# A change to a kernel

A Trainium2 kernel in raw Bass. Each change is traced through the code before it is run; then its result is given, and at the end why.

## The inputs

From the reference program:

~~~python
D_MODEL = 1024
BATCH = 1
SEQ = 512
DEPTH = 1
DEC_BATCH = 8
DEC_SEQ = 4
PAST_LEN = 4096
PAGE_SIZE = 128
N_META = 16
D_CONF = D_MODEL
CONF_K = 31
D_INNER = 2 * D_MODEL
SSM_HEAD_DIM = 64
SSM_HEADS = D_INNER // SSM_HEAD_DIM
SSM_GROUPS = 8
SSM_STATE = 128
SSM_K = 4
CONV_DIM = D_INNER + 2 * SSM_GROUPS * SSM_STATE
SSD_CHUNK = 128
SSM_NORM_GROUPS = SSM_GROUPS
N_GATES = 2
N_IN = 2 * D_CONF + D_INNER + CONV_DIM + SSM_HEADS + N_GATES * D_MODEL
N_EXPERT_GROUPS = 4
EXPERTS_PER_GROUP = 8
N_EXPERTS = N_EXPERT_GROUPS * EXPERTS_PER_GROUP
TOP_K_INNER = 2
D_EXPERT = D_MODEL // 4
EPS = 1e-6
kernel_name = "hybrid_conformer_ssd_hmoe_step"
~~~

The reference program's inputs, by name, type and shape:

~~~text
x_prompt: float32 [1, 512, 1024]
x_sample: float32 [8, 4, 1024]
state_conf_conv: float32 [1, 8, 30, 1024]
state_ssm_conv: float32 [1, 8, 3, 4096]
state_ssm: float32 [1, 8, 32, 64, 128]
meta_tokens: float32 [16, 1024]
norm_mix_w: float32 [1, 1024]
w_in: float32 [1, 1024, 10272]
conf_dw_w: float32 [1, 31, 1024]
conf_dw_b: float32 [1, 1024]
conf_ln_g: float32 [1, 1024]
conf_ln_b: float32 [1, 1024]
conf_out_w: float32 [1, 1024, 1024]
conf_out_b: float32 [1, 1024]
ssm_conv_w: float32 [1, 4, 4096]
ssm_conv_b: float32 [1, 4096]
dt_bias: float32 [1, 32]
a_log: float32 [1, 32]
d_skip: float32 [1, 32]
ssm_norm_w: float32 [1, 2048]
ssm_out_w: float32 [1, 2048, 1024]
gate_b: float32 [1, 2048]
w_o: float32 [1, 1024, 1024]
norm_ffn_w: float32 [1, 1024]
router_group_w: float32 [1, 1024, 4]
router_group_b: float32 [1, 4]
router_expert_w: float32 [1, 1024, 32]
router_expert_b: float32 [1, 32]
exp_w1: float32 [1, 32, 1024, 256]
exp_w3: float32 [1, 32, 1024, 256]
exp_w2: float32 [1, 32, 256, 1024]
norm_final_w: float32 [1024]
~~~

## The kernel

This version passes the check below. Parts that the changes do not touch are left out, as marked.

~~~python
from contextlib import ExitStack, contextmanager
import concourse.bass as bass
from concourse import mybir
F32 = mybir.dt.float32
F32R = mybir.dt.float32r
U32 = mybir.dt.uint32
ALU = mybir.AluOpType
ACT = mybir.ActivationFunctionType
AX_X = mybir.AxisListType.X
P = 128
D = 1024
KD = D // P
NSAMP, TSAMP = 8, 4
META, SEQ = 16, 512
SAMP = NSAMP * TSAMP
PROMPT = META + SEQ
T = SAMP + PROMPT
CK, SK = 31, 4
G = 8
HG = 4
NH = G * HG
HD = 64
N = 128
DI = 2 * D
EPS = 1e-6
CHUNK = 128
CHUNKS = [(0, SAMP), (SAMP, META)] + [(SAMP + META + CHUNK * i, CHUNK) for i in range(SEQ // CHUNK)]
ORDER = [1, 2, 3, 4, 5, 0]
# ... lines 29 to 31 left out
R_CW, R_CB, R_LG, R_LB, R_OB, R_NMIX = 0, CK, CK + 1, CK + 2, CK + 3, CK + 4
R_X, R_BC = CK + 5, CK + 15
R_NW = CK + 25
R_GB = CK + 27
R_DS = CK + 29
NR = CK + 31
UO = 208
USPLIT = 512 - UO
RING = 2
# ... lines 41 to 49 stand in the diff
    def link(self, ins):
        ins.then_inc(self.sem, 1)
        self.n += 1
        self.eng.wait_ge(self.sem, self.base + self.n)
# ... lines 54 to 68 left out
def trunk(nc, A, O, keep):
    cs = keep["cs"]
    ident, ones = keep["ident"], keep["ones"]
    w_in = A["w_in"][0]
    with ExitStack() as ctx:
        def sb(name, shape, dt=F32):
            return ctx.enter_context(nc.sbuf_tensor(name, shape, dt))
        sem = ctx.enter_context(semaphores(nc))
# ... lines 77 to 85 left out
        h0 = scr[:, 0:2048].rearrange("p (i b n) -> p i b n", i=2, b=NSAMP)
        h0T = scr[:, 2048:4096].rearrange("p (i b m) -> p i b m", i=2, b=NSAMP)
        Bblk = scr[0:SAMP, 4096:5120].rearrange("p (b n) -> p b n", b=NSAMP)
        stage = sb("stage", [P, 3 * D + KD * NH])
# ... lines 90 to 95 left out
        gc = sb("gc", [P, NR])
        U = sb("U", [P, P])
        SL = sb("SL", [P, P])
        Ub = sb("Ub", [SAMP, SAMP])
        SLb = sb("SLb", [SAMP, SAMP])
# ... lines 101 to 106 left out
        aa = sb("aa", [P, 6, NH])
        tail = sb("tail", [P, 6, NH])
# ... lines 109 to 112 left out
        cv = sb("cv", [P, 4, T])
        th = sb("th", [P, 2, T])
        a_p = sb("a_p", [P, CK - 1 + PROMPT])
        a_s = sb("a_s", [P, NSAMP, CK - 1 + TSAMP])
        cacc = sb("cacc", [P, T])
# ... lines 118 to 135 stand in the diff
        pk = sb("pk", [P, 4, 27])
        pk_rows = sb("pk_rows", [27, 4, P])
# ... lines 138 to 151 stand in the diff
        s_zero, s_const, s_sq, s_var, s_sqrt, s_xs, s_fill, s_fillfree = map(
            sem, ("s_zero", "s_const", "s_sq", "s_var", "s_sqrt", "s_xs", "s_fill", "s_fillfree"))
        s_dtp, s_dte, s_dtl, s_a, s_tp, s_te, s_pro = map(
# ... lines 155 to 162 stand in the diff
        s_pk, s_out, s_outev = map(sem, ("s_pk", "s_out", "s_outev"))
        s_ident, s_ss, s_expA, s_stc, s_sts, s_g, s_gst = map(
            sem, ("s_ident", "s_ss", "s_expA", "s_stc", "s_sts", "s_g", "s_gst"))
        s_ds0, s_dsr, s_settled = sem("s_ds0"), sem("s_dsr"), sem("s_settled")
        c_dve, c_act, c_pool = map(sem, ("c_dve", "c_act", "c_pool"))
        block = ctx.enter_context(nc.Block())
        def settled(eng):
            eng.sem_inc(s_settled, 1)
# ... lines 171 to 182 left out
        def _(sp):
# ... lines 184 to 189 left out
            for i in range(2):
                dst = crow[R_X + 5 * i:R_X + 5 * i + 5, :].rearrange("r (g c) -> r g c", g=G)
                src = cw[:, 0:DI].rearrange("k (g i c) -> i k g c", i=2, g=G)[i]
                sp.dma_start(dst[0:SK], src).then_inc(s_crow, 16)
                src = cb[:, 0:DI].rearrange("k (g i c) -> i k g c", i=2, g=G)[i]
# ... lines 195 to 198 left out
                dst = crow[R_NW + i:R_NW + i + 1, :].rearrange("r (g c) -> r g c", g=G)
                src = A["ssm_norm_w"].rearrange("k (g i c) -> i k g c", i=2, g=G)[i]
# ... lines 201 to 203 left out
            def w_block(g, k):
# ... lines 205 to 207 left out
                src = w_in.rearrange("(k p) n -> p k n", p=P)[:, :, bass.ds(first, P)]
# ... lines 209 to 214 left out
            for t in range(2):
                src = A["state_conf_conv"][0].rearrange("(t b) r c -> t (b r) c", t=2)[t]
# ... lines 217 to 220 left out
            def states_in(g):
                sp.wait_ge(s_pro, 1)
                sp.wait_ge(s_st_h, 32 * g + 1)
# ... lines 224 to 229 stand in the diff
                for i in range(2):
                    sp.dma_start(dst[g, i], h0[:, i]).then_inc(s_st_h, 16)
# ... lines 232 to 250 left out
                sp.dma_start(keep["aconv"][g], aout[:, :]).then_inc(s_ast, 16)
            def blocks(g, ks):
                for k in ks:
                    low_done(sp, *((g, k - RING) if k >= RING else (g - 1, k - RING + BLOCKS)))
# ... lines 255 to 261 stand in the diff
                states_in(g)
                blocks(g, range(8, BLOCKS))
# ... lines 264 to 278 left out
            sp.wait_ge(s_st_pk, 96 * G + 1)
            sp.wait_ge(s_st_pa, 80 * G + 1)
            sp.wait_ge(s_st_hp, 16 * G + 1)
            sp.wait_ge(s_st_conf, 16)
# ... lines 283 to 289 stand in the diff
            for m in (U, SL, ones, Ub, SLb, Bm):
                pool.memset(m[:, :], 1.0).then_inc(s_zero, 1)
            pool.memset(ident[:, :], 0.0).then_inc(s_zero, 1)
# ... lines 293 to 305 left out
            mask(SLb3, ALU.is_ge, TSAMP - 1, [[TSAMP, NSAMP], [0, TSAMP]], -1)
            mask(Bm[:, :], ALU.is_ge, 0, [[-TSAMP, NSAMP]], 1)
# ... lines 308 to 313 stand in the diff
                pool.wait_ge(s_wh, BLOCKS * g + k + 1)
                settled(pool)
                low(pool, k).then_inc(s_wlp, 1)
# ... lines 317 to 367 stand in the diff
                        pool.wait_ge(s_y, 6 * g + j + 1)
                        settled(pool)
                        pool.tensor_tensor(hTd[:, :, :], hT[:, :, :], d4, ALU.mult).then_inc(s_hTd, 1)
# ... lines 371 to 381 stand in the diff
                        pool.tensor_copy(pk[:, :, 0:3], raw_p[:, :, PROMPT:PROMPT + 3]).then_inc(s_pk, 1)
                        for q in range(4):
                            pool.tensor_copy(pk[:, q, 3:27].rearrange("p (b r) -> p b r", b=NSAMP),
                                             raw_s[:, q, :, TSAMP:TSAMP + 3]).then_inc(s_pk, 1)
# ... lines 386 to 396 left out
        def u_cols(i, a, b):
            return pu[i % 2][:, UO + a:UO + b]
        @block.scalar
        def _(act):
# ... lines 401 to 412 left out
            def split(g, k):
                act.wait_ge(s_w[k % RING], BLOCKS // RING * 16 * g + 16 * (k // RING + 1))
                act.activation(wh[:, k % RING].rearrange("p k m -> p (k m)"),
                               ring[:, k % RING].rearrange("p k m -> p (k m)"), ACT.Copy).then_inc(s_wh, 1)
# ... lines 417 to 425 left out
            act.wait_ge(s_dtb, 32)
            act.activation(expA[:, :], expA[:, :], ACT.Exp).then_inc(s_expA, 1)
# ... lines 428 to 443 stand in the diff
                    if k + RING < BLOCKS or not is_last:
                        multiplied(act, g, k)
                        split(*split_next(g, k))
                def evac(r):
                    act.wait_ge(s_u, U0 + r + 2)
# ... lines 449 to 473 left out
                act.activation(zc[:, 0, :], u_cols(0, 0, T), ACT.Copy, scale=0.5).then_inc(s_ufree, 1)
                silu(3)
# ... lines 476 to 510 stand in the diff
                                   scale=0.5).then_inc(s_g, 1)
                    act.wait_ge(s_g, 2 * g + i + 2)
                    act.sem_inc(s_ufree, 1)
                    act.dma_start(keep["gates"][i, g], gbuf[:, :]).then_inc(s_gst, 16)
                def h0_copy(r):
# ... lines 516 to 532 stand in the diff
                act.activation(th[:, :, :], ybuf[:, :, :], ACT.Square).then_inc(s_sq2, 1)
                act.wait_ge(s_out, 2 * g + 2)
# ... lines 535 to 537 left out
                act.activation(pk_rows[:, :, :].rearrange("r q c -> r (q c)"), pC[0:27, :], ACT.Copy).then_inc(s_outev, 1)
                act.wait_ge(s_out, 2 * g + 2 + 1)
# ... lines 540 to 546 stand in the diff
                group(g)
            group(G - 1, is_last=True)
            act.wait_ge(s_gst, 32 * G + 1)
        @block.tensor
        def _(pe):
            fill_no = [0]
            def fill(parts):
                n = fill_no[0]
                bank = (pS, pT)[n % 2]
# ... lines 556 to 581 left out
            for ci, (c, S) in enumerate(CHUNKS):
                for j in range(KD):
                    for n, (x, w) in enumerate(((xh, wdh), (xl, wdh), (xh, wdl))):
                        last = pe.matmul(pC[0:S, NH * ci:NH * ci + NH], x[:, j, c:c + S], w[:, j, :],
                                         start=(j == 0 and n == 0), stop=(j == KD - 1 and n == 2))
# ... lines 587 to 601 stand in the diff
                    pe.wait_ge(s_ufree, U0 + max(r, 1))
                def block(k, halves=(0, 1)):
                    r = U_OF[k]
                    for h in halves:
# ... lines 606 to 613 left out
                        if h == 1:
                            last.then_inc(s_u, 1)
# ... lines 616 to 639 stand in the diff
                    c, S = CHUNKS[ci]
                    pe.wait_ge(s_W, 6 * g + j + 2)
                    pe.wait_ge(s_xtl, 6 * g + j + 2)
                    pe.wait_ge(s_y, 6 * g + j + 1)
                    pe.wait_ge(s_outev, 3 * g + 1)
# ... lines 645 to 651 stand in the diff
                            pe.matmul(pC[:, P * i:P * i + S], hT[:, 2 * i:2 * i + 2, :], cv[:, 3, c:c + S],
                                      start=True, stop=True)
                    if ci == 0:
                        pe.wait_ge(s_h0tev, 4 * g + 4)
                        for i in range(2):
                            for b in range(NSAMP):
                                last = pe.matmul(pC[:, P * i + TSAMP * b:P * i + TSAMP * b + TSAMP],
# ... lines 659 to 675 stand in the diff
                    pe.wait_ge(s_Bblk, g + 1)
                    if r < 2:
                        pe.wait_ge(s_h0tev, 4 * g + r + 3)
# ... lines 679 to 713 stand in the diff
                states_turned(3)
                stage2(5)
# ... lines 716 to 722 left out
                last.then_inc(s_out, 1)
                for i in range(2):
                    pe.transpose(pY[:, P * i:P * i + P], hT[:, 2 * i:2 * i + 2, :].rearrange("n h p -> n (h p)"), ident[:, :])
# ... lines 726 to 732 stand in the diff
                    last.then_inc(s_u, 1)
        @block.vector
        def _(dve):
# ... lines 736 to 784 left out
            for f in range(2):
                dve.wait_ge(s_fill, n + 1)
                dve.tensor_copy(stS[:, 16 * f:16 * f + 16, :],
# ... lines 788 to 794 stand in the diff
                last = dve.tensor_tensor(dtt[0:S, ci, :], pC[0:S, NH * ci:NH * ci + NH], dtb[0:S, :], ALU.add)
# ... lines 796 to 799 left out
            dve.wait_ge(s_expA, 1)
# ... lines 801 to 809 stand in the diff
                k.enter(g, DVE_STEPS)
                def split(kk):
                    dve.wait_ge(s_wh, BLOCKS * g + kk + 1)
                    low(dve, kk).then_inc(s_wld, 1)
                def conf_tap(j):
# ... lines 815 to 821 left out
                    if j == 0:
                        bias = gc[:, R_CB:R_CB + 1]
# ... lines 824 to 832 left out
                def ssm_conv(q):
# ... lines 834 to 839 left out
                    for j in range(SK):
                        wj = gc[:, r + j:r + j + 1]
                        i_s, i_p = raw_s[:, q, :, j:j + TSAMP], raw_p[:, q, j:j + PROMPT]
                        if j == 0:
                            bias = gc[:, r + SK:r + SK + 1]
# ... lines 845 to 853 left out
                def silu(q):
                    dve.wait_ge(s_thx, 4 * g + q + 1)
                    stt(cv[:, q, :], th[:, q % 2, :], 1.0, cv[:, q, :], ALU.add, ALU.mult).then_inc(s_cv, 1)
                def stage1(j):
# ... lines 858 to 869 stand in the diff
                    ci = ORDER[j]
                    c, S = CHUNKS[ci]
                    dve.wait_ge(s_pe2, 6 * g + j + 2)
                    yv = pY[:, 0:2 * P].rearrange("p (i t) -> p i t", i=2)[:, :, 0:S]
                    if ci == 1:
                        for i in range(2):
                            stt(ybuf[:, i, c:c + S], cv[:, i, c:c + S], gc[:, R_DS + i:R_DS + i + 1], yv[:, i, :])
                    else:
                        v = yi[:, :, 0:S]
                        k.link(dve.tensor_tensor(v, pC[:, 0:2 * P].rearrange("p (i t) -> p i t", i=2)[:, :, 0:S],
                                                 Ed[:, :, c:c + S], ALU.mult))
                        k.link(dve.tensor_tensor(v, v, yv, ALU.add))
                        for i in range(2):
                            last = stt(ybuf[:, i, c:c + S], cv[:, i, c:c + S], gc[:, R_DS + i:R_DS + i + 1],
                                       yi[:, i, 0:S])
                    st = pC[:, 2 * P:4 * P].rearrange("p (h q) -> p h q", h=HG)
                    if ci == 1:
                        last = dve.tensor_copy(hT[:, :, :], st)
                    elif ci > 1:
                        dve.wait_ge(s_hTd, 4 * g + j)
                        last = dve.tensor_tensor(hT[:, :, :], hTd[:, :, :], st, ALU.add)
                    last.then_inc(s_y, 1)
# ... lines 892 to 898 left out
                split(6)
                dve.wait_ge(s_ufree, U_TILES * g + 6 + 1)
# ... lines 901 to 906 stand in the diff
                dve.wait_ge(s_ga, 2 * g + 2)
                split(7)
                tap = iter(range(CK))
# ... lines 910 to 928 stand in the diff
                dve.wait_ge(s_y, 6 * g + 6 + 1)
                stt(ybuf[:, :, :], ybuf[:, :, :], 0.5, zc[:, :, :], ALU.mult, ALU.mult).then_inc(s_yz, 1)
                for r in range(4):
                    dve.wait_ge(s_hs, 4 * g + r + 2)
                    dve.wait_ge(s_h0t, 4 * g + 4)
                    for b in range(4):
# ... lines 935 to 951 stand in the diff
NT = len(OT)
ROW = [0] + [SAMP + P * t for t in range(NT - 1)]
NE, NGR, EPG, DE = 32, 4, 8, 256
SLOT = 128
PAIRS = 2 * (SAMP + SEQ)
NTILE = NE + (PAIRS - NE) // SLOT
# ... lines 958 to 960 left out
def mixer(nc, A, O, keep):
    cs, x1, ones = keep["cs"], keep["x1"], keep["ones"]
    with ExitStack() as ctx:
        def sb(name, shape, dt=F32):
            return ctx.enter_context(nc.sbuf_tensor(name, shape, dt))
        sem = ctx.enter_context(semaphores(nc))
# ... lines 967 to 994 left out
        c_dve = sem("m_dve")
# ... lines 996 to 998 left out
        def bank(h, t):
# ... lines 1000 to 1235 left out
    x1, ident, ones, pos, wgt = (keep[n] for n in ("x1", "ident", "ones", "pos", "wgt"))
    with ExitStack() as ctx:
        def sb(name, shape, dt=F32):
            return ctx.enter_context(nc.sbuf_tensor(name, shape, dt))
        sem = ctx.enter_context(semaphores(nc))
# ... lines 1241 to 1287 left out
        c_dve, c_pool = sem("r_dve"), sem("r_pool")
# ... lines 1289 to 1477 left out
    ident = keep["ident"]
    with ExitStack() as ctx:
        def sb(name, shape, dt=F32):
            return ctx.enter_context(nc.sbuf_tensor(name, shape, dt))
        sem = ctx.enter_context(semaphores(nc))
# ... lines 1483 to 1494 left out
        py = ctx.enter_context(nc.psum_tensor("ey", [P, 1024], F32))
# ... lines 1496 to 1499 left out
        s_yst = [sem(f"e_yst{b}") for b in range(2)]
        s_zero, s_xh, s_xl, s_h, s_th, s_s, s_act, s_at, s_ah, s_al, s_y, s_yev = map(sem, (
            "e_zero", "e_xh", "e_xl", "e_h", "e_th", "e_s", "e_act", "e_at", "e_ah", "e_al", "e_y", "e_yev"))
        s_wh, s_wl, s_w2h, s_w2l = map(sem, ("e_wh", "e_wl", "e_w2h", "e_w2l"))
# ... lines 1504 to 1636 left out
            def rows(i, b):
                c = act.value_load(keep["first"][0:1, bass.ds(i, 1)], min_val=0, max_val=PAIRS)
                act.wait_ge(s_h, finished(i - 2))
                act.activation(xh[:, b], xc[:, :, bass.ds(c, P)], ACT.Copy).then_inc(s_xh, 1)
# ... lines 1641 to 1687 left out
            def rows(i, b):
                c = dve.value_load(keep["first"][0:1, bass.ds(i, 1)], min_val=0, max_val=PAIRS)
                dve.wait_ge(s_xh, finished(i))
                dve.wait_ge(s_h, finished(i - 2))
                low(xl[:, b], xc[:, :, bass.ds(c, P)], xh[:, b]).then_inc(s_xl, 1)
# ... lines 1693 to 1715 left out
def finish(nc, A, O, keep):
    pos, wgt = keep["pos"], keep["wgt"]
    with ExitStack() as ctx:
        def sb(name, shape, dt=F32):
            return ctx.enter_context(nc.sbuf_tensor(name, shape, dt))
        sem = ctx.enter_context(semaphores(nc))
# ... lines 1722 to 1727 left out
        s_nf, s_x2, s_sum, s_var, s_sd, s_out, s_st = map(sem, ("f_nf", "f_x2", "f_sum", "f_var", "f_sd", "f_out", "f_st"))
        s_ye = [sem(f"f_ye{n}") for n in range(2 * NT)]
        s_x1, c_dve = [sem(f"f_x1{n}") for n in range(2)], sem("f_dve")
        block = ctx.enter_context(nc.Block())
        @block.sync
        def _(sp):
# ... lines 1734 to 1736 left out
            for t, (c, S) in enumerate(OT):
                sp.wait_ge(s_out, t + 1)
                dst = (O["y_sample"].rearrange("b t d -> (b t) d") if t == 0
# ... lines 1740 to 1799 left out
def program(nc, A, O):
    with ExitStack() as ctx:
        def sb(name, shape, dt=F32):
            return ctx.enter_context(nc.sbuf_tensor(name, shape, dt))
# ... lines 1804 to 1809 stand in the diff
                "ysc": nc.dram_tensor("slot_rows", (NTILE * SLOT, D), F32, kind="Internal").ap()}
        keep["ident"], keep["ones"], keep["rstd"] = sb("ident", [P, P]), sb("ones", [P, P]), sb("rstd", [P, 8])
# ... lines 1812 to 1814 left out
        with ExitStack() as outer:
            keep["x1"] = outer.enter_context(nc.sbuf_tensor("x1", [P, NT, D], F32))
            with nc.sbuf_tensor("cs", [P, KD, NR], F32) as keep["cs"], \
                    nc.sbuf_tensor("wraw", [P, 2, 2 * D], F32) as keep["wraw"]:
# ... lines 1819 to 1823 left out
def kernel(**inputs):
# ... lines 1825 to 1830 left out
    for name, value in inputs.items():
        a = _np.ascontiguousarray(value)
        arrays[f"in_{name}"] = a
        A[name] = nc.dram_tensor(f"in_{name}", a.shape, _mybir.dt.float32, kind="ExternalInput").ap()
    for name, shape in _OUTS:
        O[name] = nc.dram_tensor(f"out_{name}", shape, _mybir.dt.float32, kind="ExternalOutput").ap()
# ... lines 1837 to 1839 left out
~~~

## The check

Each version is built for the chip and then run in the instruction-level simulator with its race detector on. The run must end, and the outputs must be finite and agree with the reference within bounds. A version can fail by a data race, a semaphore race, a deadlock, NaN or inf, wrong values, a read of memory that it has not written, or a refusal by the build. The simulator fills memory that was never written with NaN and refuses most reads of bytes that still belong to an earlier tile.

## Change 1, to the kernel above

~~~diff
--- before.py
+++ after.py
@@ -41,9 +41,9 @@
 POOL_LOW = 6
 DVE_STEPS = 59
 N_CROW = 18
-U_TILES = 14
+U_TILES = 12
 BLOCKS = 10
-U_OF = [0, 1, 2, 3, 4, 5, 8, 9, 10, 11]
+U_OF = list(range(BLOCKS))
 class Steps:
     def __init__(self, eng, sem):
         self.eng, self.sem, self.base, self.n = eng, sem, 0, 0
@@ -118,18 +118,18 @@
         ybuf = sb("ybuf", [P, 2, T])
         zc = sb("zc", [P, 2, T])
         Ed = sb("Ed", [P, 2, T])
-        ab = sb("ab", [P, 6, HG * HD])
         ds0 = sb("ds0", [1, NH])
         dsrow = cv[0:1, :, :].rearrange("p q t -> p (q t)")[:, 0:DI]
         gbuf = sb("gbuf", [P, T])
-        aah, aal = sb("aah", [P, 6, NH], F32R), sb("aal", [P, 6, NH], F32R)
-        aUh, aUl = sb("aUh", [P, HG, P], F32R), sb("aUl", [P, HG, P], F32R)
-        SLr, SLbr = sb("SLr", [P, P], F32R), sb("SLbr", [SAMP, SAMP], F32R)
-        Lx = sb("Lx", [P, HG, P])
-        Tt = sb("Tt", [P, 4, P])
+        cums = sb("cums", [P, 6, NH])
+        gcum = sb("gcum", [P, 6, HG])
+        decT = sb("decT", [NH, 2, T])
+        cumB = stage[:, 0:HG * T].rearrange("p (h t) -> p h t", h=HG)
+        Lx = sb("Lx", [P, 2, HG, P])
+        Tt = sb("Tt", [P, 2, 4, P])
         cbm = sb("cbm", [P, P])
-        xdt = sb("xdt", [P, HG, HD])
-        xtl = sb("xtl", [P, HG, HD])
+        xdt = sb("xdt", [P, 2, HG, HD])
+        xtl = sb("xtl", [P, 2, HG, HD])
         hT = sb("hT", [P, HG, HD])
         hTd = sb("hTd", [P, HG, HD])
         yi = sb("yi", [P, 2, P])
@@ -138,14 +138,15 @@
         pa = sb("pa", [P, 62])
         pa_rows = sb("pa_rows", [62, P])
         hout = sb("hout", [P, 2, P])
-        xt = (Tt, Lx)
+        xt = (Tt[:, 0], Lx[:, 0])
         pu = [ctx.enter_context(nc.psum_tensor(f"pu{i}", [P, 1024], F32)) for i in range(2)]
         pS, pT, pC, pY = (ctx.enter_context(nc.psum_tensor(n, [P, 512], F32)) for n in ("pS", "pT", "pC", "pY"))
+        turn = (pT, pS)
         s_x, s_crow, s_conf, s_ssm, s_wdt, s_dtb = map(
             sem, ("s_x", "s_crow", "s_conf", "s_ssm", "s_wdt", "s_dtb"))
         s_w = [sem(f"s_w{i}") for i in range(RING)]
-        s_xt, s_xh, s_xl, s_wdh, s_wdl, s_wh, s_wlp, s_wld, s_ast, s_yst, s_slr, s_aah, s_wraw = map(
-            sem, ("s_xt", "s_xh", "s_xl", "s_wdh", "s_wdl", "s_wh", "s_wlp", "s_wld", "s_ast", "s_yst", "s_slr", "s_aah", "s_wraw"))
+        s_xt, s_xh, s_xl, s_wdh, s_wdl, s_wh, s_wlp, s_wld, s_ast, s_yst, s_wraw = map(
+            sem, ("s_xt", "s_xh", "s_xl", "s_wdh", "s_wdl", "s_wh", "s_wlp", "s_wld", "s_ast", "s_yst", "s_wraw"))
         s_h0 = sem("s_h0")
         s_st_conf, s_st_h, s_st_pk, s_st_pa, s_st_hp = map(
             sem, ("s_st_conf", "s_st_h", "s_st_pk", "s_st_pa", "s_st_hp"))
@@ -155,8 +156,10 @@
             sem, ("s_dtp", "s_dte", "s_dtl", "s_a", "s_tp", "s_te", "s_pro"))
         s_gc, s_u, s_ufree, s_raw, s_st, s_conv, s_thx, s_cv = map(
             sem, ("s_gc", "s_u", "s_ufree", "s_raw", "s_st", "s_conv", "s_thx", "s_cv"))
-        s_pre, s_ab, s_pe1, s_L, s_T, s_W, s_xtl, s_hTd, s_pe2, s_y = map(
-            sem, ("s_pre", "s_ab", "s_pe1", "s_L", "s_T", "s_W", "s_xtl", "s_hTd", "s_pe2", "s_y"))
+        s_cum, s_cumt, s_dect, s_decw, s_dec, s_gcb, s_R = map(
+            sem, ("s_cum", "s_cumt", "s_dect", "s_decw", "s_dec", "s_gcb", "s_R"))
+        s_pe1, s_L, s_T, s_W, s_xtl, s_hTd, s_pe2, s_y = map(
+            sem, ("s_pe1", "s_L", "s_T", "s_W", "s_xtl", "s_hTd", "s_pe2", "s_y"))
         s_ga, s_cconv, s_z, s_yz, s_sq2, s_rec, s_yn = map(
             sem, ("s_ga", "s_cconv", "s_z", "s_yz", "s_sq2", "s_rec", "s_yn"))
         s_h0t, s_h0tev, s_Bblk, s_hs, s_hnew = map(sem, ("s_h0t", "s_h0tev", "s_Bblk", "s_hs", "s_hnew"))
@@ -224,6 +227,19 @@
                 src = A["state_ssm"][0].rearrange("b (g i h) p n -> g i (h p) b n", i=2, h=2)
                 for i in range(2):
                     sp.dma_start(h0[:, i], src[g, i]).then_inc(s_h0, 16)
+            def decays_in(g):
+                if isinstance(g, int) and g == 0:
+                    sp.wait_ge(s_decw, 16)
+                else:
+                    sp.wait_ge(s_hnew, 4 * g + 1)
+                    sp.wait_ge(s_R, 6 * g)
+                    settled(sp)
+                rows = keep["decay"][0].rearrange("(g h) t -> g (h t)", g=G)[g]
+                sp.dma_start(stage[:, 0:HG * T], rows.partition_broadcast(P)).then_inc(s_dec, 16)
+                for h in range(2):
+                    for i in range(2):
+                        rows = keep["decay"][1].rearrange("(g i h) t -> g i h t", g=G, i=2)[g, i, h]
+                        sp.dma_start(Ed[HD * h:HD * h + HD, i, :], rows.partition_broadcast(HD)).then_inc(s_dec, 16)
             def results_out(g):
                 sp.wait_ge(s_hnew, 4 * g + 4 + 1)
                 dst = O["new_ssm_sample"][0].rearrange("b (g i h) p n -> g i (h p) b n", i=2, h=2)
@@ -255,7 +271,9 @@
                     settled(sp)
                     w_block(g, k)
             def group(g, last=False):
-                blocks(g, range(RING, 6))
+                blocks(g, range(RING, 5))
+                decays_in(g)
+                blocks(g, range(5, 6))
                 if not isinstance(g, int) or g > 0:
                     results_out(g - 1)
                 blocks(g, range(6, 8))
@@ -283,7 +301,7 @@
         @block.gpsimd
         def _(pool):
             for started in (s_st_h, s_pe1, s_pe2, s_yn, s_u, s_g, s_cconv, s_conv, s_y, s_hs,
-                            s_out, s_hnew, s_ufree, s_pk, s_xtl, s_W,
+                            s_out, s_hnew, s_ufree, s_pk, s_xtl, s_W, s_L,
                             s_gst, s_st_pk, s_st_pa, s_st_hp, s_outev, s_ast, s_yst):
                 pool.sem_inc(started, 1)
             k = Steps(pool, c_pool)
@@ -308,6 +326,7 @@
             mask(Bm[:, :], ALU.is_ge, TSAMP - 1, [[TSAMP, NSAMP]], -1)
             pool.memset(tail[:, :, :], 0.0).then_inc(s_const, 1)
             pool.memset(dtt[:, :, :], 0.0).then_inc(s_const, 1)
+            pool.memset(cums[:, :, :], 0.0).then_inc(s_const, 1)
             pool.memset(raw_p[:, :, 0:SK - 1], 0.0).then_inc(s_const, 1)
             pool.memset(a_p[:, 0:CK - 1], 0.0).then_inc(s_const, 1)
             def split(g, k):
@@ -317,51 +336,35 @@
             split(0, 0)
             split(0, 1)
             pool.wait_ge(s_pro, 1)
-            def a_over_channels(g, js):
-                for j in js:
-                    S = CHUNKS[j][1]
-                    a4 = aa[0:S, j, bass.ds(HG * g, HG)].unsqueeze(2)
-                    pool.tensor_copy(ab[0:S, j, :].rearrange("s (h p) -> s h p", h=HG),
-                                     a4.broadcast_to([S, HG, HD])).then_inc(s_ab, 1)
             def group(g, is_last=False):
                 split(g, 2)
                 split(g, 3)
                 pool.wait_ge(s_yn, 2 * g + 1)
-                pool.wait_ge(s_u, U_TILES * g + 1)
                 pool.wait_ge(s_g, 2 * g + 1)
-                pool.wait_ge(s_cconv, g + 1)
                 settled(pool)
-                pool.tensor_copy(gc[:, :], cs[:, g, :]).then_inc(s_gc, 1)
+                pool.tensor_copy(gc[:, R_X:NR], cs[:, g, R_X:NR]).then_inc(s_gc, 1)
                 pool.wait_ge(s_conv, 4 * g + 1)
                 settled(pool)
                 for q, m in enumerate((2 * g, 2 * g + 1, G * 2 + g, G * 3 + g)):
                     pool.tensor_copy(raw_s[:, q, :, 0:SK - 1],
                                      stS[:, m, :].rearrange("p (b r) -> p b r", b=NSAMP)).then_inc(s_sts, 1)
+                split(g, 4)
+                pool.wait_ge(s_cconv, g + 1)
+                pool.wait_ge(s_L, 6 * g + 1)
+                settled(pool)
+                pool.tensor_copy(gc[:, 0:R_X], cs[:, g, 0:R_X]).then_inc(s_gcb, 1)
                 pool.tensor_copy(a_s[:, :, 0:CK - 1],
                                  stC[:, g, :].rearrange("p (b r) -> p b r", b=NSAMP)).then_inc(s_stc, 1)
-                split(g, 4)
-                a_over_channels(g, range(3))
-                a_over_channels(g, range(3, 6))
+                pool.tensor_copy(gcum[:, :, :], cums[:, :, bass.ds(HG * g, HG)]).then_inc(s_gcb, 1)
                 split(g, 5)
-                def decay_rows(j):
-                    ci = ORDER[j]
-                    S = CHUNKS[ci][1]
-                    um = (Ub if ci == 0 else U)[0:S, 0:S].unsqueeze(1).broadcast_to([S, HG, S])
-                    pool.wait_ge(s_pe1, 6 * g + j + 1)
-                    settled(pool)
-                    for rows, a in ((aUh, aah), (aUl, aal)):
-                        a4 = a[0:S, ci, bass.ds(HG * g, HG)].bitcast(F32).unsqueeze(2)
-                        pool.tensor_tensor(rows[0:S, :, 0:S], a4.broadcast_to([S, HG, S]), um,
-                                           ALU.mult).then_inc(s_pre, 1)
-                decay_rows(0)
                 for j in range(6):
                     ci = ORDER[j]
                     S = CHUNKS[ci][1]
                     t4 = tail[0:S, ci, bass.ds(HG * g, HG)].unsqueeze(2).broadcast_to([S, HG, HD])
                     pool.wait_ge(s_T, 6 * g + j + 1)
                     settled(pool)
-                    pool.tensor_tensor(xtl[0:S, :, :],
-                                       Tt[0:S, 0:2, :].rearrange("s i (h p) -> s (i h) p", h=2), t4,
+                    pool.tensor_tensor(xtl[0:S, j % 2, :, :],
+                                       Tt[0:S, j % 2, 0:2, :].rearrange("s i (h p) -> s (i h) p", h=2), t4,
                                        ALU.mult).then_inc(s_xtl, 1)
                     if 0 < j < 5:
                         d4 = Dl[:, ci, bass.ds(HG * g, HG)].unsqueeze(2).broadcast_to([P, HG, HD])
@@ -371,11 +374,9 @@
                     if j == 5:
                         pool.wait_ge(s_hs, 4 * g + 1)
                         settled(pool)
-                        pool.tensor_tensor(Bblk, Tt[0:SAMP, 2, :].unsqueeze(1).broadcast_to([SAMP, NSAMP, N]),
+                        pool.tensor_tensor(Bblk, Tt[0:SAMP, 1, 2, :].unsqueeze(1).broadcast_to([SAMP, NSAMP, N]),
                                            Bm[:, :].unsqueeze(2).broadcast_to([SAMP, NSAMP, N]),
                                            ALU.mult).then_inc(s_Bblk, 1)
-                    if j < 5:
-                        decay_rows(j + 1)
                     if j == 0:
                         pool.wait_ge(s_out, 2 * g + 1)
                         settled(pool)
@@ -428,16 +429,21 @@
             act.wait_ge(s_dte, 1)
             k.link(act.activation(tmp2[:, :, :], tmp2[:, :, :], ACT.Exp))
             act.activation(tmp2[:, :, :], tmp2[:, :, :], ACT.Ln, bias=1.0).then_inc(s_dtl, 1)
-            act.wait_ge(s_const, 4)
-            act.activation(SLr[:, :], SL[:, :], ACT.Copy).then_inc(s_slr, 1)
-            act.activation(SLbr[:, :], SLb[:, :], ACT.Copy).then_inc(s_slr, 1)
-            act.wait_ge(s_a, 1)
-            act.activation(aah[:, :, :], aa[:, :, :], ACT.Copy).then_inc(s_aah, 1)
+            act.wait_ge(s_const, 5)
             act.wait_ge(s_tp, 1)
-            for ci, (c, S) in enumerate(CHUNKS):
-                act.activation(tail[0:S, ci, :], pY[0:S, NH * ci:NH * ci + NH], ACT.Exp).then_inc(s_te, 1)
+            full = slice(2 * NH, 6 * NH)
+            for out, bank, f, s in ((cums, pC, ACT.Copy, s_cum), (tail, pY, ACT.Exp, s_te)):
+                for ci, S in ((0, SAMP), (1, META)):
+                    act.activation(out[0:S, ci, :], bank[0:S, NH * ci:NH * ci + NH], f).then_inc(s, 1)
+                act.activation(out[:, 2:6, :].rearrange("p c h -> p (c h)"), bank[:, full], f).then_inc(s, 1)
             act.activation(Dl[:, 1:6, :], pY[:, 7 * NH:12 * NH].rearrange("p (c h) -> p c h", c=5),
                            ACT.Exp).then_inc(s_te, 1)
+            act.wait_ge(s_cumt, 1)
+            for n, f in enumerate((ACT.Copy, ACT.Exp)):
+                act.activation(decT[:, n, 0:T - CHUNK], pT[0:NH, 0:T - CHUNK], f).then_inc(s_dect, 1)
+                act.activation(decT[:, n, T - CHUNK:T], pS[0:NH, 0:CHUNK], f).then_inc(s_dect, 1)
+            act.wait_ge(s_dect, 4)
+            act.dma_start(keep["decay"].rearrange("n h t -> h n t"), decT[:, :, :]).then_inc(s_decw, 16)
             def group(g, is_last=False):
                 U0 = U_TILES * g
                 def split_behind(k):
@@ -476,35 +482,45 @@
                 split_behind(5)
                 evac(5)
                 act.activation(zc[:, 1, :], u_cols(1, 0, T), ACT.Tanh, scale=0.5).then_inc(s_ufree, 1)
-                for i in range(2):
-                    evac(6 + i)
-                    act.wait_ge(s_hnew, 4 * g + 1)
-                    act.activation(Ed[:, i, :], u_cols(i, 0, T), ACT.Exp).then_inc(s_ufree, 1)
-                def chunk(j):
+                def decay(j):
+                    ci = ORDER[j]
+                    c, S = CHUNKS[ci]
+                    L = Lx[:, j % 2]
+                    if j == 0:
+                        act.wait_ge(s_dec, 80 * g + 80)
+                        act.wait_ge(s_gcb, 2 * g + 2)
+                    act.wait_ge(s_pe2, 6 * g + max(j, 1))
+                    for h in range(HG):
+                        last = act.activation(L[0:S, h, 0:S], cumB[0:S, h, c:c + S], ACT.Relu,
+                                              bias=gcum[0:S, ci, h:h + 1], scale=-1.0)
+                    last.then_inc(s_R, 1)
+                    act.wait_ge(s_R, 6 * g + j + 1)
+                    act.activation(L[0:S, :, 0:S], L[0:S, :, 0:S], ACT.Exp, scale=-1.0).then_inc(s_L, 1)
+                def rows(j):
                     ci = ORDER[j]
                     S = CHUNKS[ci][1]
+                    src, dst = turn[j % 2], Tt[:, j % 2]
                     act.wait_ge(s_pe1, 6 * g + j + 2)
-                    act.wait_ge(s_pe2, 6 * g + j + 1)
-                    act.activation(Lx[0:S, :, 0:S], pS[0:S, :].rearrange("s (h t) -> s h t", h=HG)[:, :, 0:S],
-                                   ACT.Exp).then_inc(s_L, 1)
-                    act.wait_ge(s_W, 6 * g + j + 1)
-                    act.wait_ge(s_xtl, 6 * g + j + 1)
-                    act.wait_ge(s_hs, 4 * g + 1)
+                    act.wait_ge(s_W, 6 * g + max(j, 1))
+                    act.wait_ge(s_xtl, 6 * g + max(j, 1))
+                    act.wait_ge(s_pe2, 6 * g + max(j, 1))
+                    if j < 2:
+                        act.wait_ge(s_hs, 4 * g + 1)
                     if S == P:
-                        act.activation(Tt[:, :, :].rearrange("s a t -> s (a t)"), pT[:, :], ACT.Copy).then_inc(s_T, 1)
+                        act.activation(dst.rearrange("s a t -> s (a t)"), src[:, :], ACT.Copy).then_inc(s_T, 1)
                     else:
-                        act.activation(Tt[0:S, 0:3, :].rearrange("s a t -> s (a t)"), pT[0:S, 0:3 * P], ACT.Copy)
-                        act.activation(Tt[0:S, 3, 0:S], pT[0:S, 3 * P:3 * P + S], ACT.Copy).then_inc(s_T, 1)
+                        act.activation(dst[0:S, 0:3, :].rearrange("s a t -> s (a t)"), src[0:S, 0:3 * P], ACT.Copy)
+                        act.activation(dst[0:S, 3, 0:S], src[0:S, 3 * P:3 * P + S], ACT.Copy).then_inc(s_T, 1)
                 def z(i):
                     split_behind(6 + i)
-                    evac(8 + i)
+                    evac(6 + i)
                     act.wait_ge(s_ga, 2 * g + 2)
                     act.wait_ge(s_cv, 4 * g + 3 + i)
                     act.activation(th[:, i, :], u_cols(i, 0, T), ACT.Tanh, scale=0.5).then_inc(s_z, 1)
                     act.activation(zc[:, i, :], u_cols(i, 0, T), ACT.Copy).then_inc(s_ufree, 1)
                 def gate(i):
                     split_behind(8 + i)
-                    evac(10 + i)
+                    evac(8 + i)
                     act.wait_ge(s_gc, g + 1)
                     act.wait_ge(s_gst, 32 * g + 16 * i + 1)
                     act.activation(gbuf[:, :], u_cols(i, 0, T), ACT.Tanh, bias=gc[:, R_GB + i:R_GB + i + 1],
@@ -516,17 +532,22 @@
                     act.wait_ge(s_h0t, 4 * g + r + 1)
                     act.wait_ge(s_pe2, 6 * g + 1)
                     act.activation(h0T[:, r // 2, 4 * (r % 2):4 * (r % 2) + 4, :].rearrange("p b m -> p (b m)"),
-                                   (pS, pT)[r % 2][:, :], ACT.Copy).then_inc(s_h0tev, 1)
-                chunk(0)
+                                   turn[r % 2][:, :], ACT.Copy).then_inc(s_h0tev, 1)
+                decay(0)
+                decay(1)
+                rows(0)
+                rows(1)
                 z(0)
-                chunk(1)
-                chunk(2)
+                for j in (2, 3):
+                    decay(j)
+                    rows(j)
                 z(1)
-                chunk(3)
-                chunk(4)
+                for j in (4, 5):
+                    decay(j)
+                    rows(j)
+                h0_copy(0)
                 gate(0)
-                chunk(5)
-                for r in range(4):
+                for r in range(1, 4):
                     h0_copy(r)
                 gate(1)
                 act.wait_ge(s_yz, g + 1)
@@ -540,7 +561,7 @@
                 act.activation(hout[:, :, :].rearrange("p i n -> p (i n)"), pY[:, 0:2 * P], ACT.Copy).then_inc(s_outev, 1)
                 act.activation(pa_rows[:, :], pY[0:62, 2 * P:3 * P], ACT.Copy).then_inc(s_outev, 1)
                 for r in range(2):
-                    evac(12 + r)
+                    evac(10 + r)
                     act.activation(zc[:, 0, 280 * r:280 * r + 280], pu[r][:, 0:280], ACT.Sqrt,
                                    scale=1.0 / (2 * P), bias=eps[:, :]).then_inc(s_ufree, 1)
             with act.Fori(0, G - 1) as g:
@@ -587,15 +608,23 @@
             last.then_inc(s_dtp, 1)
             pe.wait_ge(s_a, 1)
             for ci, (c, S) in enumerate(CHUNKS):
+                pe.matmul(pC[0:S, NH * ci:NH * ci + NH], (Ub if ci == 0 else U)[0:S, 0:S], aa[0:S, ci, :],
+                          start=True, stop=True)
+            for ci, (c, S) in enumerate(CHUNKS):
                 pe.matmul(pY[0:S, NH * ci:NH * ci + NH], (SLb if ci == 0 else SL)[0:S, 0:S], aa[0:S, ci, :],
                           start=True, stop=True)
             for ci, (c, S) in enumerate(CHUNKS[1:], 1):
                 last = pe.matmul(pY[:, NH * (6 + ci):NH * (7 + ci)], ones[0:S, :], aa[0:S, ci, :],
                                  start=True, stop=True)
             last.then_inc(s_tp, 1)
-            pe.wait_ge(s_te, 7)
-            pe.wait_ge(s_slr, 2)
             pe.wait_ge(s_fillfree, 17)
+            pe.wait_ge(s_cum, 3)
+            for ci, (c, S) in enumerate(CHUNKS):
+                out = pT[0:NH, c:c + S] if c + S <= T - CHUNK else pS[0:NH, 0:S]
+                last = pe.transpose(out, cums[0:S, ci, :], ident[0:S, 0:S])
+            last.then_inc(s_cumt, 1)
+            pe.wait_ge(s_te, 4)
+            pe.wait_ge(s_dect, 4)
             with pe.Fori(0, G) as g:
                 U0 = U_TILES * g
                 def free(r):
@@ -616,24 +645,18 @@
                 def stage1(j):
                     ci = ORDER[j]
                     c, S = CHUNKS[ci]
-                    pe.wait_ge(s_pre, 12 * g + 2 * j + 2)
+                    out = turn[j % 2]
                     if j == 0:
+                        pe.wait_ge(s_cv, 4 * g + 4)
+                    if j < 2:
                         pe.wait_ge(s_hnew, 4 * g + 1)
                     else:
-                        pe.wait_ge(s_L, 6 * g + j)
+                        pe.wait_ge(s_T, 6 * g + j - 1)
                     if S < P:
                         settled(pe)
-                    for n, rows in enumerate((aUh, aUl)):
-                        pe.matmul(pS[0:S, :].rearrange("s (h t) -> s h t", h=HG)[:, :, 0:S],
-                                  (SLbr if ci == 0 else SLr)[0:S, 0:S], rows[0:S, :, 0:S],
-                                  start=(n == 0), stop=(n == 1))
-                    if j == 0:
-                        pe.wait_ge(s_cv, 4 * g + 4)
-                    else:
-                        pe.wait_ge(s_T, 6 * g + j)
                     for q in range(3):
-                        pe.transpose(pT[0:S, P * q:P * q + P], cv[:, q, c:c + S], ident[:, :])
-                    pe.matmul(pT[0:S, 3 * P:3 * P + S], cv[:, 2, c:c + S], cv[:, 3, c:c + S],
+                        pe.transpose(out[0:S, P * q:P * q + P], cv[:, q, c:c + S], ident[:, :])
+                    pe.matmul(out[0:S, 3 * P:3 * P + S], cv[:, 2, c:c + S], cv[:, 3, c:c + S],
                               start=True, stop=True).then_inc(s_pe1, 1)
                 def stage2(j):
                     ci = ORDER[j]
@@ -645,7 +668,7 @@
                     yv = pY[:, 0:2 * P].rearrange("p (i t) -> p i t", i=2)
                     for h in range(HG):
                         half = HD * (h % 2)
-                        last = pe.matmul(yv[half:half + HD, h // 2, 0:S], xdt[0:S, h, :], Lx[0:S, h, 0:S],
+                        last = pe.matmul(yv[half:half + HD, h // 2, 0:S], xdt[0:S, j % 2, h, :], Lx[0:S, j % 2, h, 0:S],
                                          start=True, stop=True)
                     if ci >= 2:
                         for i in range(2):
@@ -659,17 +682,17 @@
                                                  h0T[:, i, b, :], cv[:, 3, TSAMP * b:TSAMP * b + TSAMP],
                                                  start=True, stop=True)
                     else:
-                        last = pe.matmul(pC[:, 2 * P:4 * P], Tt[0:S, 2, :], xtl[0:S, :, :], start=True, stop=True)
+                        last = pe.matmul(pC[:, 2 * P:4 * P], Tt[0:S, j % 2, 2, :], xtl[0:S, j % 2, :, :], start=True, stop=True)
                     last.then_inc(s_pe2, 1)
                 def states_turned(r):
                     if r == 0:
                         pe.wait_ge(s_h0, 32 * g + 32)
                     if r < 2:
-                        pe.wait_ge((s_L, s_T)[r], 6 * g + 6)
+                        pe.wait_ge(s_T, 6 * g + 5 + r)
                     else:
                         pe.wait_ge(s_h0tev, 4 * g + r - 1)
                     for b in range(4):
-                        last = pe.transpose((pS, pT)[r % 2][:, P * b:P * b + P], h0[:, r // 2, 4 * (r % 2) + b, :],
+                        last = pe.transpose(turn[r % 2][:, P * b:P * b + P], h0[:, r // 2, 4 * (r % 2) + b, :],
                                             ident[:, :])
                     last.then_inc(s_h0t, 1)
                 def states_added(r):
@@ -679,35 +702,28 @@
                     else:
                         pe.wait_ge(s_hnew, 4 * g + r)
                     i, q = r // 2, r % 2
-                    pe.matmul((pS, pT)[r % 2][:, :], xtl[0:SAMP, 2 * i:2 * i + 2, :],
+                    pe.matmul(turn[r % 2][:, :], xtl[0:SAMP, 1, 2 * i:2 * i + 2, :],
                               Bblk[:, 4 * q:4 * q + 4, :], start=True, stop=True).then_inc(s_hs, 1)
                 for k in range(6):
                     block(k)
-                pe.wait_ge(s_ab, 6 * g + 6)
-                for i in range(2):
-                    free(6 + i)
-                    for ci, (c, S) in enumerate(CHUNKS):
-                        last = pe.matmul(u_cols(i, c, c + S), ab[0:S, ci, P * i:P * i + P],
-                                         (Ub if ci == 0 else U)[0:S, 0:S], start=True, stop=True)
-                    last.then_inc(s_u, 1)
                 block(6, (0,))
                 stage1(0)
+                stage1(1)
                 block(6, (1,))
                 stage2(0)
-                stage1(1)
+                stage1(2)
                 block(7, (0,))
                 stage2(1)
-                stage1(2)
+                stage1(3)
                 block(7, (1,))
                 stage2(2)
-                stage1(3)
+                stage1(4)
                 block(8, (0,))
                 stage2(3)
-                stage1(4)
+                stage1(5)
+                states_turned(0)
                 block(8, (1,))
                 stage2(4)
-                stage1(5)
-                states_turned(0)
                 states_turned(1)
                 block(9, (0,))
                 states_turned(2)
@@ -726,7 +742,7 @@
                 pe.transpose(pY[0:62, 2 * P:3 * P], pa[:, :], ident[:, :]).then_inc(s_out, 1)
                 pe.wait_ge(s_sq2, g + 1)
                 for r in range(2):
-                    free(12 + r)
+                    free(10 + r)
                     for i in range(2):
                         last = pe.matmul(pu[r][:, 0:280], ones[:, :], th[:, i, 280 * r:280 * r + 280],
                                          start=(i == 0), stop=(i == 1))
@@ -788,7 +804,7 @@
                                 (pS, pT)[n % 2][:, :].rearrange("p (q s) -> p q s", q=16)[:, :, 0:24])\
                    .then_inc(s_fillfree, 1)
                 n += 1
-            dve.wait_ge(s_const, 4)
+            dve.wait_ge(s_const, 5)
             dve.wait_ge(s_dtb, 32)
             dve.wait_ge(s_dtp, 1)
             for ci, (c, S) in enumerate(CHUNKS):
@@ -801,9 +817,7 @@
             k.link(dve.tensor_tensor(dtt[:, :, :], tmp1[:, :, :], tmp2[:, :, :], ALU.add))
             stt(aa[:, :, :], dtt[:, :, :], -1.0, expA[:, :].unsqueeze(1).broadcast_to([P, 6, NH]),
                 ALU.mult, ALU.mult).then_inc(s_a, 1)
-            dve.wait_ge(s_aah, 1)
-            k.link(dve.tensor_tensor(aal[:, :, :], aa[:, :, :], aah[:, :, :].bitcast(F32), ALU.subtract))
-            dve.wait_ge(s_te, 7)
+            dve.wait_ge(s_te, 4)
             dve.tensor_tensor(tail[:, :, :], tail[:, :, :], dtt[:, :, :], ALU.mult).then_inc(s_pro, 1)
             dve.wait_ge(s_pro, 1)
             with dve.Fori(0, G) as g:
@@ -858,12 +872,13 @@
                     ci = ORDER[j]
                     S = CHUNKS[ci][1]
                     um = (Ub if ci == 0 else U)[0:S, 0:S]
+                    rows, L = Tt[:, j % 2], Lx[:, j % 2]
                     dve.wait_ge(s_T, 6 * g + j + 1)
-                    k.link(dve.tensor_tensor(cbm[0:S, 0:S], Tt[0:S, 3, 0:S], um, ALU.mult))
+                    k.link(dve.tensor_tensor(cbm[0:S, 0:S], rows[0:S, 3, 0:S], um, ALU.mult))
                     dt4 = dtt[0:S, ci, bass.ds(HG * g, HG)].unsqueeze(2).broadcast_to([S, HG, HD])
-                    dve.tensor_tensor(xdt[0:S, :, :], Tt[0:S, 0:2, :].rearrange("s i (h p) -> s (i h) p", h=2),
+                    dve.tensor_tensor(xdt[0:S, j % 2, :, :], rows[0:S, 0:2, :].rearrange("s i (h p) -> s (i h) p", h=2),
                                       dt4, ALU.mult)
-                    dve.tensor_tensor(Lx[0:S, :, 0:S], Lx[0:S, :, 0:S],
+                    dve.tensor_tensor(L[0:S, :, 0:S], L[0:S, :, 0:S],
                                       cbm[0:S, 0:S].unsqueeze(1).broadcast_to([S, HG, S]),
                                       ALU.mult).then_inc(s_W, 1)
                 def stage2(j):
@@ -901,6 +916,7 @@
                 dve.wait_ge(s_stc, g + 1)
                 dve.wait_ge(s_pk, 7 * g + 1)
                 dve.wait_ge(s_cconv, g + 1)
+                dve.wait_ge(s_gcb, 2 * g + 2)
                 stt(a_s[:, :, CK - 1:], zc[:, 1, 0:SAMP].rearrange("p (b r) -> p b r", b=NSAMP), 1.0,
                     zc[:, 0, 0:SAMP].rearrange("p (b r) -> p b r", b=NSAMP), ALU.add, ALU.mult).then_inc(s_ga, 1)
                 stt(a_p[:, CK - 1:], zc[:, 1, SAMP:T], 1.0, zc[:, 0, SAMP:T], ALU.add, ALU.mult).then_inc(s_ga, 1)
@@ -910,19 +926,19 @@
                 def taps(n):
                     for _ in range(n):
                         conf_tap(next(tap))
-                taps(2)
+                taps(3)
+                dve.wait_ge(s_dec, 80 * g + 80)
                 stage1(0)
-                taps(2)
-                stage2(0)
-                for j in range(1, 6):
-                    stage1(j)
-                    if j in (1, 3):
+                stage1(1)
+                for j in range(5):
+                    taps(1)
+                    stage2(j)
+                    if j < 4:
+                        stage1(j + 2)
+                    if j in (0, 2):
                         split(8 + j // 2)
-                    if j < 5:
-                        taps(2)
-                        stage2(j)
                 dve.wait_ge(s_z, 2 * g + 2)
-                dve.wait_ge(s_ufree, U_TILES * g + 10 + 1)
+                dve.wait_ge(s_ufree, U_TILES * g + 8 + 1)
                 k.link(stt(zc[:, :, :], th[:, :, :], 1.0, zc[:, :, :], ALU.add, ALU.mult))
                 taps(8)
                 stage2(5)
@@ -935,17 +951,17 @@
                         bb, i = 4 * (r % 2) + b, r // 2
                         last = stt(h0[:, i, bb, :], h0[:, i, bb, :],
                                    Ed[:, i, TSAMP * bb + TSAMP - 1:TSAMP * bb + TSAMP],
-                                   (pS, pT)[r % 2][:, P * b:P * b + P])
+                                   turn[r % 2][:, P * b:P * b + P])
                     last.then_inc(s_hnew, 1)
                 taps(4)
-                dve.wait_ge(s_ufree, U_TILES * g + 14 + 1)
+                dve.wait_ge(s_ufree, U_TILES * g + 12 + 1)
                 dve.reciprocal(zc[:, 1, :], zc[:, 0, :]).then_inc(s_rec, 1)
                 dve.wait_ge(s_rec, g + 1)
                 dve.wait_ge(s_yst, 16 * g + 1)
                 for i in range(2):
                     stt(yout[:, i, :], ybuf[:, i, :], gc[:, R_NW + i:R_NW + i + 1], zc[:, 1, :],
                         ALU.mult, ALU.mult).then_inc(s_yn, 1)
-                taps(7)
+                taps(11)
                 assert next(tap, None) is None
                 k.leave(G)
 OT = [(0, SAMP)] + CHUNKS[2:]
@@ -1804,6 +1820,7 @@
         keep = {"gates": nc.dram_tensor("gates", (2, KD, P, T), F32, kind="Internal").ap(),
                 "aconv": nc.dram_tensor("conv_rows", (KD, P, T), F32, kind="Internal").ap(),
                 "yrows": nc.dram_tensor("ssd_rows", (G, 2, P, T), F32, kind="Internal").ap(),
+                "decay": nc.dram_tensor("decay_rows", (2, NH, T), F32, kind="Internal").ap(),
                 "xs": nc.dram_tensor("xs_rows", (SAMP + SEQ, D), F32, kind="Internal").ap(),
                 "x1_rows": nc.dram_tensor("x1_rows", (SAMP + SEQ, D), F32, kind="Internal").ap(),
                 "sorted": nc.dram_tensor("sorted", (NSORT * P, 1), U32, kind="Internal").ap(),
~~~

### Trace

**Step 1. Hunks in order.**
- Constants: `U_TILES` 14 to 12; `U_OF` becomes `range(10)`.
- Buffers: `ab, aah, aal, aUh, aUl, SLr, SLbr` go. `cums, gcum, decT` arrive, with `cumB` as a view of `stage`. `Lx, Tt, xdt, xtl` get two slots; `turn = (pT, pS)`.
- Semaphores: `s_slr, s_aah, s_pre, s_ab` go; `s_cum, s_cumt, s_dect, s_decw, s_dec, s_gcb, s_R` arrive.
- SP: `decays_in` loads `stage` and `Ed` between blocks 4 and 5.
- Pool: `s_L` is started at 1, `cums` is zeroed, `gc` is copied in two parts, `gcum` is copied, `decay_rows` goes.
- ACT: copies `cums`, builds `decT`, stores it; `chunk` becomes `decay` and `rows`.
- PE: cumulative sums into `pC`, transposes into `pT`/`pS`, the `Ed` tiles go, stages are reordered.
- DVE: slots, taps and stages reordered, tile counts changed.
- DRAM: `decay_rows` is added.

**Step 2. Space.** Removed per partition: 6144+1536+4096+512+128 = 12416 bytes. Added: 768+96+4480+2048+2048+1024+1024 = 11488. The total shrinks. `cumB` needs 4·560 = 2240 floats of `stage`'s 3328. Three more semaphores net is a small growth.

**Step 3. Prologue counts.** Pool's `s_const` memsets are `tail, dtt, cums, raw_p, a_p` = 5, matching both waits. The ACT loop gives `s_cum` 2+1 = 3 and `s_te` 3+1 = 4. PE waits 3 and 4, DVE waits 4. `s_dect` gets 4, as waited.
`pC` held the dt sums that DVE reads; PE rewrites it after `s_a`, which follows that read. Columns reach 192. The transposes take c+S ≤ 432 into `pT` and the last chunk into `pS[0:32, 0:128]`, after `s_fillfree` 17. Each output is a single start=True product, so clearing of written bits loses no sum. PE enters the groups after `s_te` 4 and `s_dect` 4, so ACT has finished with all four banks.

**Step 4. Is the mathematics the same?** `cums` is an inclusive sum within each chunk, through `U` or `Ub`. Relu gives max(cum_s − cum_t, 0), and Exp with scale −1 gives exp(cum_t − cum_s) for s ≤ t, because `aa` is negative. For s > t the value is finite and at most 1, and `cbm`, masked by `U`/`Ub`, multiplies it by zero. Sample entries across blocks are masked too. `Ed` takes exp(cum) for head 4g+2i+h on partitions 64h onward, the layout of the states. The differences stay in fp32.

**Step 5. Does the DMA overwrite live data?** `decays_in(0)` waits `s_decw` 16, which follows `s_dect`, `s_cumt` and PE's `s_fillfree` 17 and dt products. Prologue uses of `stage` in lines left out cannot be listed. The printed chain does follow the fills and projections.
For g = 1, `s_hnew` ≥ 5 is the start plus four updates, so the last `Ed` reads are over. `s_R` ≥ 6 means all six Relu groups read `cumB`. Five DMAs give 80 per group, and both ACT and DVE wait `80 * g + 80`, the full count. The next group's DMAs come only after `s_hnew` and `s_R`, both behind those waits. No partial count can pass. The Trainium skill's DMA page asks for exactly such a full count before trusting data.
`decay_rows` is read after `s_decw` reached 16.

**Step 6. `gc` and `gcum`.** The upper part has readers in `ssm_conv`, `stage2`, the norm and the gates. `s_yn` ≥ 2g+1 and `s_g` ≥ 2g+1 cover group g−1. The lower part waits `s_cconv` ≥ g+1, and DVE waits `s_gcb` ≥ 2g+2 before the taps. `gcum` waits `s_L` ≥ 6g+1, the start plus all of group g−1; ACT waits `s_gcb` ≥ 2g+2. `cums` is complete, since Pool passed `s_pro`, which follows `s_te` 4.

**Step 7. Slots.** For j = 0, 1, `s_pe2` ≥ 6g+1 is the end of group g−1. For j = 2 it is 6g+2: stage 0 is done, the last user of slot 0. At j = 5, 6g+5 is stage 3. `s_W` and `s_xtl` use the same numbers, covering DVE's and Pool's reads of `Tt`. `xtl` slot 1 is read again by `states_added`; ACT's `s_hs` ≥ 4g+1 at j < 2 holds the next `Tt`, hence the next `xtl`. `Bblk` reads `Tt` slot 1, right for j = 5.
Does DVE's multiply see Exp's result, with only `s_T` waited? `decay(j)` precedes `rows(j)` on ACT; the PSUM page calls that queue strict FIFO. Relu to Exp has its own `s_R` wait.
`stage1(0)` and `stage1(1)` are now adjacent on DVE and share `cbm`. The second write follows the first multiply's read in queue order, a write after read only; the new value is then linked before use.

**Step 8. Banks.** PE `stage1(j)` for j ≥ 2 waits `s_T` ≥ 6g+j−1, so rows j−2 were copied from the same bank. `states_turned(0)` waits 6g+5 (row 4, `pT`), and `(1)` waits 6g+6 (row 5, `pS`). `states_turned(2)` waits `s_h0tev` 4g+1, the copy of `pT`; `states_added(0)` waits 4g+3. `stage1(0)` and `stage1(1)` both wait `s_hnew` 4g+1, after DVE's reads.

**Step 9. Tile counters.** `s_u` rises 10+2 per group. `s_ufree` also rises 12, with z at 6, 7, gates at 8, 9 and norm at 10, 11. `free(r)` at r = 8 demands tiles 0..6 free. DVE's `+ 8 + 1` and `+ 12 + 1` agree, and parity of `pu` holds.
Taps: 3+5+8+4+11 = 31. Links per group do not change, so `DVE_STEPS` 59 stays.

**Step 10. Cycles?** Start: ACT `decay(0)`, `decay(1)` need no current stage; `rows(0)`, `rows(1)` need `stage1(0)`, `stage1(1)`, which precede PE's second half of block 6. z(0) needs block 6 complete; before it PE needs nothing from z(0). DVE `stage1(2)` needs `rows(2)`, which needs PE `stage1(2)` after `stage2(0)`, needing only W and xtl of 0.
Middle: `block(8)` needs z(0) and DVE `split(8)` after `stage1(2)`. PE's `states_turned(0)` precedes the rest of block 8 and needs `rows(4)`. That needs z(1), `stage2(2)` and `stage1(4)`, all earlier.
End: `rows(5)` needs `stage2(3)` and `stage1(5)`. `h0_copy(0)` precedes `gate(0)`, which needs block 8. `stage2(5)` needs `h0_copy(3)`, before `gate(1)`. Pool's `hTd` at j waits `stage2(j-1)`, which needs no later Pool work.
SP at group g waits only on group g−1, whose last ACT splits use next blocks 0 and 1, already queued ahead of `decays_in`. In group 0 ACT stores `decT` before its group, so `s_decw` arrives.

**Step 11. Weighing.** No fault was found. The riskiest new access is the broadcast load into `stage` and `Ed`; it is closed by `sp.wait_ge(s_hnew, 4 * g + 1)`, `sp.wait_ge(s_R, 6 * g)` and, at the start, `s_decw`. What remains uncertain is prologue use of `stage` and `xt` in lines left out. The forecast is a pass.

Verdict before the run: it passes the check (chance of passing: 83 in 100).

### Result

The version failed with a data race.

~~~text
RaceCondition: Single-core race (core 0)
WRITE(cbm) without proper synchronization with prior op READ(cbm) which is DVE instruction #100, but this WRITE is only synchronized with DVE instructions through #98.
Prior Instruction I-2718 : DVE TensorTensor out=[dt.float32@Lx_set:[[1024, 16], [128, 4], [1, 16]]] in=[dt.float32@Lx_set:[[1024, 16], [128, 4], [1, 16]], dt.float32@cbm_set:[[128, 16], [0, 4], [1, 16]]] op=AluOpType.mult  update:S[s_W]++1
Current Instruction I-2722 : DVE TensorTensor wait:S[s_T]>=R[DVE_tmp_2719] out=[dt.float32@cbm_set:[[128, 128], [1, 128]]] in=[dt.float32@Tt_set+896:[[1024, 128], [1, 128]], dt.float32@U_set:[[128, 128], [1, 128]]] op=AluOpType.mult  update:S[c_dve]++1
~~~

## Trying a fix

The message names DVE against DVE on `cbm`. Prior I-2718 (#100) is the `Lx` multiply of `stage1(0)`, 16 wide (META), incrementing `s_W`. Current I-2722 is the first write in `stage1(1)`, 128 wide. The only link between is on `stage1(0)`'s own `cbm` write, which matches #98; `xdt` is #99. Step 7 named this pair but accepted queue order, which the check does not. The adjacent `stage1(0)`, `stage1(1)` of the reordered DVE hunk set it off; formerly `stage2(0)` waited on `s_pe2`, which follows PE's wait on `s_W`. Before `stage1(2)`, `s_pe2` again covers only multiply 0. With the single `cbm`, the repair must order each `cbm` write after the previous multiply. A wait on `s_W` inside `stage1` does this for all six stages, without a second slot.

~~~diff
--- before.py
+++ after.py
@@ -874,4 +874,5 @@
                     um = (Ub if ci == 0 else U)[0:S, 0:S]
                     rows, L = Tt[:, j % 2], Lx[:, j % 2]
+                    dve.wait_ge(s_W, 6 * g + j + 1)
                     dve.wait_ge(s_T, 6 * g + j + 1)
                     k.link(dve.tensor_tensor(cbm[0:S, 0:S], rows[0:S, 3, 0:S], um, ALU.mult))
~~~

`s_W` starts at 1 and rises once per stage, so `6 * g + j + 1` is exactly the multiply before stage j, already queued on DVE. No cycle arises, and later `s_W` increments follow the wait in DVE's own program order. `DVE_STEPS`, tap counts and space stay as they are. The other slots (`xdt`, `Lx`, `Tt`) and `yi` were rechecked and hold. The remaining risk is a second fault hidden by this early stop, likely around left-out lines. Chance of passing: 77 in 100.

The patched version passed the check.

The run confirms that the check accepts `dve.wait_ge(s_W, 6 * g + j + 1)`; it was not run on a chip. The wait orders each overwrite of `cbm` after the multiply that read the old value. The cause says "The only link between is on `stage1(0)`'s own `cbm` write"; that link precedes the READ, so nothing linked lies between READ and WRITE. The cause names the adjacent stages alone; the relaxed wait in ACT's `rows` was needed for the race too. The printed code shows no other place to mend.

## Why change 1 failed

The deciding rule comes from the message: on the Vector engine an overwrite needs a wait or an explicit drain that covers the earlier read. Before the change, PE's `s_W` wait inside `stage2(j)`, passed on by `s_pe2`, supplied it for each next stage. ACT's old wait for `s_W` ≥ `6 * g + j + 1` before it raised `s_T` supplied it a second time.

Harm on a chip is unclear. The Vector page measures stale reads after writes, and the PSUM page calls the VectorE queue strict FIFO; neither settles whether a later write can pass an earlier read.

The trace in hindsight. Step 7 went wrong. It found the exact place, then closed it with "The second write follows the first multiply's read in queue order, a write after read only". Queue order was taken as sufficient without looking for a semaphore path from that multiply to the next `cbm` write.

The wait on `s_T` does not supply that path. ACT's `rows(1)` asks for `s_W` ≥ `6 * g + max(j, 1)` = 6g+1, which the start increment and the earlier groups already meet.

The reordering weakened the protection beyond the first pair. The `s_pe2` wait before `stage1(j + 2)` covers multiply j, while the last reader of the single `cbm` is multiply j+1. From `stage2(1)` on, the links inside `stage2` come after that multiply; before `stage1(2)`, only the left-out body of a tap could hold one. The patched version waits at each stage.

The link cited in step 7 protects the new value for its reader, not the old value's reader. Step 11's "No fault was found" falls with it. Step 10's "SP at group g waits only on group g−1" is too wide: for k ≥ `RING`, `blocks` calls `low_done` for block k − `RING` of group g itself. That slip has no part in this race. The byte sums, the net of three semaphores, the tile counts and the 31 taps recount correctly.

To carry over. When a reordering puts two calls of a stage next to each other on one engine, or a wait is relaxed because some buffers get two slots, list every scratch buffer left single. For each, trace a semaphore path or find an explicit drain from its last reader to the next writer, since this check does not accept queue order for a write after a read between two Vector instructions.
